# A change to a kernel

A Trainium2 kernel in Tile. Each change is traced through the code before it is run; then its result is given, and at the end why.

## The inputs

From the reference program:

~~~python
D_MODEL = 2048
BATCH = 1
SEQ = 512
DEPTH = 1
CHUNK = 64
N_PREV = 8
N_BAND = N_PREV + 1
MEM_LEN = 256
HEAD_DIM = 128
W_A = 512
CONV_WIDTH = 3
H_B = 8
W_B = H_B * HEAD_DIM
H_M = 4
W_M = H_M * HEAD_DIM
N_BRANCH = 3
MAX_REL = 256
EPS = 1e-6
SPLIT_SIZES = (W_A, W_A, W_A, W_A,
               W_B, W_B, W_B, W_B,
               W_M, W_M,
               D_MODEL, D_MODEL, D_MODEL)
N_IN = sum(SPLIT_SIZES)
kernel_name = "hybrid_gated_conv_chunkattn_memory"
_drawn_inputs = setup_inputs
def setup_inputs(seed: int = 0) -> dict:
    key = jax.random.key(seed)
    ks = jax.random.split(key, 20)
    f32 = jnp.float32
    nrm = lambda k, shape, scale: jax.random.normal(k, shape, f32) * scale
    return {
        "x": nrm(ks[0], (BATCH, SEQ, D_MODEL), 1.0),
        "mem": nrm(ks[1], (BATCH, MEM_LEN, D_MODEL), 1.0),
        "norm_g": 1.0 + nrm(ks[2], (DEPTH, D_MODEL), 0.02),
        "w_in": nrm(ks[3], (DEPTH, D_MODEL, N_IN), D_MODEL ** -0.5),
        "b_gate": nrm(ks[4], (DEPTH, N_BRANCH, D_MODEL), 0.02),
        "conv_w": nrm(ks[5], (DEPTH, CONV_WIDTH, W_A), CONV_WIDTH ** -0.5),
        "q_norm_g": 1.0 + nrm(ks[6], (DEPTH, HEAD_DIM), 0.02),
        "k_norm_g": 1.0 + nrm(ks[7], (DEPTH, HEAD_DIM), 0.02),
        "rel_table": nrm(ks[8], (DEPTH, 2 * MAX_REL + 1, H_B), 0.5),
        "mem_norm_g": 1.0 + nrm(ks[9], (DEPTH, D_MODEL), 0.02),
        "w_mem_kv": nrm(ks[10], (DEPTH, D_MODEL, 2 * W_M), D_MODEL ** -0.5),
        "mq_norm_g": 1.0 + nrm(ks[11], (DEPTH, HEAD_DIM), 0.02),
        "mk_norm_g": 1.0 + nrm(ks[12], (DEPTH, HEAD_DIM), 0.02),
        "w_branch_a": nrm(ks[13], (DEPTH, W_A, D_MODEL), W_A ** -0.5),
        "w_branch_b": nrm(ks[14], (DEPTH, W_B, D_MODEL), W_B ** -0.5),
        "w_branch_m": nrm(ks[15], (DEPTH, W_M, D_MODEL), W_M ** -0.5),
        "w_out": nrm(ks[16], (DEPTH, D_MODEL, D_MODEL), (2.0 * DEPTH * D_MODEL) ** -0.5),
    }
def setup_inputs(seed=0):
    import zlib
    import numpy as np
    out = dict(_drawn_inputs(seed))
    spreads = {}
    factors = {'norm_g': 5.846,
     'b_gate': 8.0,
     'q_norm_g': 64.0,
     'k_norm_g': 64.0,
     'rel_table': 35.968,
     'mem_norm_g': 64.0,
     'mq_norm_g': 64.0,
     'mk_norm_g': 64.0}
    for name, (base, spread) in spreads.items():
        noise = np.random.default_rng([zlib.crc32(name.encode()), seed]).standard_normal(out[name].shape)
        drawn = base * np.exp(spread * noise) if base else spread * noise
        out[name] = __import__('jax').numpy.asarray(drawn.astype(out[name].dtype))
    for name, factor in factors.items():
        out[name] = (out[name] * factor).astype(out[name].dtype)
    return out
~~~

## The kernel

This version passes the check below. Parts that the changes do not touch are left out, as marked.

~~~python
import heapq
from contextlib import ExitStack
import numpy as np
import concourse.bass as bass
import concourse.tile as tile
from concourse import mybir
from concourse.masks import make_identity
from concourse._compat import with_exitstack
F32 = mybir.dt.float32
F32R = mybir.dt.float32r
AF = mybir.ActivationFunctionType
ALU = mybir.AluOpType
AX = mybir.AxisListType
PSUM = bass.MemoryType.PSUM
P = 128
D = 2048
S = 512
MEM = 256
NK = D // P
NT = S // P
NMT = MEM // P
DH = 128
HB = 8
HM = 4
KB = 2
EPS = 1e-6
NEG = -1.0e30
ZLEN = 639
A_B, A_C, A_X, A_Z = 0, 512, 1024, 1536
C_Q, C_K, C_V, C_BZ = 2048, 3072, 4096, 5120
C_MQ, C_MZ = 6144, 6656
G_A, G_B, G_M = 7168, 9216, 11264
class Engine:
    def __init__(self, tc, engine):
        self.tc, self.engine, self.last = tc, engine, None
    def __getattr__(self, op):
        def call(*args, **kwargs):
            ins = getattr(self.engine, op)(*args, **kwargs)
            if self.last is not None:
                dep = mybir.DependencyInfo(mybir.DependencyClass.NoSync, mybir.DependencyReason.DATA)
                self.tc.add_manual_dep(ins.ins, self.last, dep, reason="in order")
            self.last = ins.ins.name
            return ins
        return call
class Step:
    def __init__(self, mm, split=None):
        self.mm, self.split = mm, split
        self.loads, self.adds, self.post = [], [], []
@with_exitstack
def trunk_layer(ctx: ExitStack, tc, x, mem, gx, gm, w_in, w_kv, bg, cw, hg, relz, w_a, w_b, w_m, w_o, out):
    nc = tc.nc
    PE, ACT, DVE = Engine(tc, nc.tensor), Engine(tc, nc.scalar), Engine(tc, nc.vector)
# ... lines 53 to 62 stand in the diff
    ident = cst.tile([P, P], F32, name="ident")
    make_identity(nc, ident)
    mhalf = cst.tile([P, 8], F32, name="mhalf")
    DVE.memset(mhalf, -0.5)
    gm_sb = cst.tile([P, NK], F32, name="gm_sb")
    gx_sb = cst.tile([P, NK], F32, name="gx_sb")
# ... lines 69 to 80 stand in the diff
        return psp.tile(list(shape), F32, tag="ps", name=name)
    steps, later, todo, at = [], [], [], {}
    clock, seq, budget = [0], [0], [0.0]
    LOAD, SPLIT, TASK = 6, 2, 1.35
    def after(n, fn):
        seq[0] += 1
        heapq.heappush(later, (clock[0] + n, seq[0], fn))
    def at_step(i, fn):
        at.setdefault(i, []).append(fn)
    def task(cost, fn):
        todo.append((cost, fn))
    def run_steps():
        for i in range(-LOAD, len(steps)):
            clock[0] = i
            if i + LOAD < len(steps):
                for fn in steps[i + LOAD].loads:
                    fn()
            if i >= 0:
# ... lines 99 to 123 left out
    def rstd_of(ss, n, scale, name, r=None):
# ... lines 125 to 142 left out
        DVE.tensor_reduce(ss, ss4, axis=AX.X, op=ALU.add)
        return rstd_of(ss, 1, 1.0 / D, name, r)
    def split(hi, lo, f):
        ACT.copy(hi, f)
        DVE.tensor_tensor(lo, f, hi.bitcast(F32), op=ALU.subtract)
# ... lines 148 to 152 left out
    def load(src, name):
        raw = raw_tile(f"raw_{name}")
        SP.dma_start(raw, src.rearrange("(k p) n -> p k n", p=P))
        return raw
    def products(banks, w, acts, first, last, cont=False):
        whi, wlo = w
        for kk in range(KB):
            for t, ps in enumerate(banks):
                hi, lo = acts(kk, t)
                for i, (l, r) in enumerate(((hi, whi), (hi, wlo), (lo, whi))):
                    PE.matmul(ps, l, r[:, kk, :], start=first and kk == 0 and i == 0,
                              stop=last and kk == KB - 1 and i == 2, skip_group_check=cont)
    def slab(name, src, nk, act, nt, done):
        state = {}
        n = nk // KB
        for c in range(n):
            def do_load(c=c):
                state["raw", c] = load(src[c * KB * P:(c + 1) * KB * P, :], f"{name}_{c}")
            def do_split(c=c):
                state["w", c] = split_w(state["raw", c], f"{name}_{c}")
            def mm(c=c):
                if c == 0:
                    state["ps"] = [bank(f"ps_{name}_{t}") for t in range(nt)]
                products(state["ps"], state["w", c], lambda kk, t: act(c * KB + kk, t), c == 0, c == n - 1)
            st = Step(mm, do_split)
            st.loads.append(do_load)
# ... lines 179 to 187 stand in the diff
        def loader(b, kh, nh, c):
# ... lines 189 to 200 stand in the diff
            if p == "P1":
                if bias is None:
                    cs["a"] = cs["b"] = new("pa")
                    for t in range(2):
                        ACT.copy(cs["a"][t], b[t])
                else:
                    cs["a"], cs["b"] = new("pa"), new("pb")
                    for t in range(2):
                        DVE.tensor_tensor(cs["a"][t], b[t], bias_of(0), op=ALU.add)
                        DVE.tensor_tensor(cs["b"][t], b[t], bias_of(1), op=ALU.add)
            if p == "P5":
                cs["f"] = new("pf")
                for t in range(2):
                    DVE.tensor_tensor(cs["f"][t], b[t], cs["b"][t], op=ALU.add)
            if p == "P6":
                cs["e"] = new("pe") if bias is None else cs["b"]
                for t in range(2):
                    DVE.tensor_tensor(cs["e"][t], b[t], cs["b"][t], op=ALU.add)
# ... lines 219 to 222 left out
            if p == "P7":
                for t in range(2):
                    DVE.tensor_tensor(cs["f"][t], b[t], cs["f"][t], op=ALU.add)
                done(1, 2, cs["f"])
            if p == "P2":
                cs["g"] = new("pg")
                for t in range(2):
                    DVE.tensor_tensor(cs["g"][t], b[t], cs["a"][t], op=ALU.add)
                done(0, 0, cs["g"])
            if p == "P4":
                for t in range(2):
                    DVE.tensor_tensor(cs["a"][t], b[t], cs["a"][t], op=ALU.add)
                done(0, 2, cs["a"])
        for p in ORDER:
            for c in range(n):
                def do_split(p=p, c=c):
                    st8["w", p, c] = split_w(raw[source[p], c], f"{name}_{p}_{c}")
                def mm(p=p, c=c):
                    k = key[p]
# ... lines 242 to 248 stand in the diff
                    products(ps[k], st8["w", p, c], acts, opens and c == 0, c == n - 1, not opens)
                st = Step(mm, do_split)
                if c == n - 1:
                    st.post.append(lambda p=p: evac(p))
                steps.append(st)
# ... lines 254 to 275 stand in the diff
            piece(mraw[t], mem, t, j)
    first_loads(0)
    def mem_piece(t, k4):
        if not mT:
            for i in range(2):
                mT.append(slot(4 + i, f"mT{i}", (P, 8, MEM)))
        pt = bank(f"pt_mem{t}_{k4}", (P, 4, P))
        for j in range(4):
            PE.transpose(pt[:, j, :], mraw[t][:, k4, j * P:(j + 1) * P], ident)
        j = (k4 % 2) * 4
        DVE.tensor_tensor(mT[k4 // 2][:, j:j + 4, t * P:(t + 1) * P], pt,
                          gm_sb[:, 4 * k4:4 * k4 + 4].unsqueeze(2).broadcast_to([P, 4, P]), op=ALU.mult)
    def mem_rstd(t):
        row_rstd(squares(mraw[t], f"mem{t}"), f"mem{t}", rm[t])
    def heads_out(name, cells, t0, gcol, dst):
        st = {}
        n = len(cells)
        def sq(i, h2):
            if "ss" not in st:
                st["ss"] = sml.tile([P, 8], F32, tag="ss8", name=f"ss_{name}{t0}")
            for h in (2 * h2, 2 * h2 + 1):
                ACT.activation(junk[:, :DH], cells[i][:, h * DH:(h + 1) * DH], AF.Square,
                               accum_out=st["ss"][:, 4 * i + h:4 * i + h + 1])
        def rstd():
            st["r"] = rstd_of(st["ss"][:, :4 * n], 4 * n, 1.0 / DH, f"{name}{t0}")
        def scale(i):
            for h in range(4):
                hs = cells[i][:, h * DH:(h + 1) * DH]
                ACT.mul(hs, hs, st["r"][:, 4 * i + h:4 * i + h + 1])
        def turn(i):
            pt = bank(f"pq_{name}{t0 + i}", (P, 4, P))
            for h in range(4):
                PE.transpose(pt[:, h, :], cells[i][:, h * DH:(h + 1) * DH], ident)
            qt = cell(f"qt_{name}{t0 + i}", (P, 4, P))
            ACT.mul(qt, pt, gcol)
            after(2, lambda: SP.dma_start(dst(t0 + i), qt))
        for i in range(n):
            task(0.9, lambda i=i: sq(i, 0))
            task(0.9, lambda i=i: sq(i, 1))
        task(2.7, rstd)
        for i in range(n):
            task(1.1, lambda i=i: scale(i))
# ... lines 318 to 324 stand in the diff
        for c in range(NK // KB):
            for half in range(2):
                def do_load(c=c, half=half):
                    st["raw", c, half] = load(w_kv[c * KB * P:(c + 1) * KB * P, half * S:(half + 1) * S], f"kv{half}_{c}")
                def mm(c=c, half=half):
                    if c == 0:
                        st["ps"][half] = [bank(f"ps_kv{half}_{t}") for t in range(NMT)]
                    for k in range(c * KB, (c + 1) * KB):
                        for t, ps in enumerate(st["ps"][half]):
                            PE.matmul(ps, mT[k // 8][:, k % 8, t * P:(t + 1) * P], st["raw", c, half][:, k % KB, :],
                                      start=k == 0, stop=k == NK - 1)
                s = Step(mm)
                s.loads.append(do_load)
                if c == NK // KB - 1:
                    def post(half=half):
                        cells = []
                        for t in range(NMT):
                            kv = cell(f"kv{half}_{t}")
# ... lines 343 to 349 stand in the diff
                steps.append(s)
    kv_steps()
    for j in range(1, 4):
        steps[j - 1].loads.append(lambda j=j: first_loads(j))
    steps[2].loads.append(lambda: [SP.dma_start(d, s) for d, s in ((gx_sb, gx), (hg_sb, hg), (cw_sb, cw))])
    for i in range(16):
        steps[3 + i // 2].loads.append(lambda i=i: piece(xraw[i // 4], x, i // 4, i % 4))
    for k4 in range(4):
        at_step((-3, 0, 3, 5)[k4], lambda k4=k4: [mem_piece(t, k4) for t in range(NMT)])
    for t in range(NMT):
        at_step(9 + t, lambda t=t: mem_rstd(t))
    at_step(5, lambda: DVE.tensor_scalar_mul(qg, hg_sb, float(DH) ** -0.5))
    class Blocks:
        def __init__(self, pre, slots, place):
            self.pre, self.slots, self.place, self.at, self.part = pre, slots, place, {}, {}
# ... lines 365 to 371 stand in the diff
                self.part[key] = slot(self.place[key], name, (P, 8, MEM))
            return self.part[key][:, 4 * i:4 * i + 4, :]
        def split(self, b, i, key):
            if b not in self.at:
                self.at[b] = [slot(n, f"{self.pre}{b}_{w}", (P, 8, MEM), F32R)
                              for n, w in zip(self.slots[b], ("hi", "lo"))]
            rows = slice(4 * i, 4 * i + 4)
            split(self.at[b][0][:, rows, :], self.at[b][1][:, rows, :], self.f(key, i))
        def combine(self, d, a, b, op, i):
            DVE.tensor_tensor(self.f(d, i), self.f(a, i), self.f(b, i), op=op)
        def do(self, what, i):
            if what == "s1":
                self.combine("S12", (0, 1), (1, 1), ALU.add, i)
            elif what == "s2":
                self.combine("S12", "S12", (0, 0), ALU.subtract, i)
            elif what == "s4":
                self.combine("S4", (1, 0), "S12", ALU.subtract, i)
            elif what == "s3":
                self.combine((0, 1), (0, 0), (0, 1), ALU.subtract, i)
            else:
                key = {"A11": (0, 0), "S1": "S12", "S2": "S12", "S4": "S4", "S3": (0, 1), "A12": (1, 0), "A22": (1, 1)}
# ... lines 393 to 399 stand in the diff
            if j % 2:
                ACT.mul(xraw[t][:, j, :], xraw[t][:, j, :], r)
            else:
                DVE.tensor_scalar_mul(xraw[t][:, j, :], xraw[t][:, j, :], r)
    def x_turn(t, k4):
        pt = bank(f"pt_x{t}_{k4}", (P, 4, P))
        for j in range(4):
            PE.transpose(pt[:, j, :], xraw[t][:, k4, j * P:(j + 1) * P], ident)
        DVE.tensor_tensor(H.f((k4 // 2, t // 2), k4 % 2)[:, :, (t % 2) * P:(t % 2 + 1) * P], pt,
                          gx_sb[:, 4 * k4:4 * k4 + 4].unsqueeze(2).broadcast_to([P, 4, P]), op=ALU.mult)
    for t in range(NT):
        b = 2 + 2 * t
        at_step(b, lambda t=t: x_norm(t))
        at_step(b + 1, lambda t=t: [x_turn(t, 0), x_turn(t, 1)])
        at_step(b + 2, lambda t=t: [x_turn(t, 2), x_turn(t, 3)])
    for i in range(2):
        for n, what in ((6 + i, "A11"), (8 + i, "A12"), (11, "s1"), (12, "s3"), (13, "S3"), (14, "S1"), (15, "s2"),
                        (16, "s4"), (17 + i, "S4"), (19 + i, "S2"), (22 + i, "A22")):
            at_step(n, lambda i=i, what=what: H.do(what, i))
    def w_pair(src, c0, c1=None):
        cols = (c0, c0 + S if c1 is None else c1)
        def w(kh, nh, c):
# ... lines 422 to 461 stand in the diff
        pt = bank(f"pt_{name}", (P, 4, P))
        for j in range(4):
            PE.transpose(pt[:, j, :], c[:, j * P:(j + 1) * P], ident)
        put(pt)
    def conv():
        for j in range(4):
            u = uT[j // 2][:, j % 2, :]
            y = cell(f"cv{j}")
            ACT.mul(y, u, cw_sb[:, 2, j:j + 1])
            DVE.scalar_tensor_tensor(y[:, 1:], u[:, :S - 1], cw_sb[:, 1, j:j + 1], y[:, 1:], ALU.mult, ALU.add)
            DVE.scalar_tensor_tensor(y[:, 2:], u[:, :S - 2], cw_sb[:, 0, j:j + 1], y[:, 2:], ALU.mult, ALU.add)
# ... lines 473 to 479 stand in the diff
        turned(c, f"u{t}", put)
        if t == NT - 1:
            task(1.5, conv)
    def cx_done(half, t0, cells):
        for i, c in enumerate(cells):
            t = t0 + i
            if half:
                kept["x", t] = c
            else:
                def go(t=t, c=c):
                    DVE.tensor_mul(c, c, kept["x", t])
                    task(0.8, lambda: u_turn(t, c))
                task(0.1, go)
    def w_turn(t, c):
        def put(pt):
            wt = cell(f"wt{t}", (P, 4, P))
            ACT.copy(wt, pt)
            after(2, lambda: SP.dma_start(wt_d[:, :, t * P:(t + 1) * P], wt))
        turned(c, f"w{t}", put)
    def bz_conv_done(half, t0, cells):
        for i, c in enumerate(cells):
            t = t0 + i
            if half:
                kept["z", t] = c
                task(0.7, lambda c=c: silu(c, "az"))
            else:
                def go(t=t, c=c):
                    DVE.tensor_mul(c, c, kept["z", t])
                    task(0.8, lambda: w_turn(t, c))
                task(0.1, go)
    pair("cx", H.left, w_pair(w_in, A_C, A_X), cx_done)
# ... lines 511 to 648 stand in the diff
            ts = slice(t * P, (t + 1) * P)
# ... lines 650 to 656 stand in the diff
        g = {}
        s0 = len(steps)
        def get_g():
# ... lines 660 to 665 stand in the diff
                    mg[n] = slot(M_SLOT[n], f"mg{n}")
                DVE.tensor_tensor(mg[n][:, t, :], ps, g[t], op=ALU.mult)
                return
            DVE.tensor_tensor(g[t], ps, g[t], op=ALU.mult)
            DVE.tensor_tensor(mg[n][:, t, :], mg[n][:, t, :], g[t], op=ALU.add)
# ... lines 671 to 679 stand in the diff
            PE.transpose(pt[:, j, :], mg[n][:, t, j * P:(j + 1) * P], ident)
        ACT.copy(M.f((n // 2, t // 2), n % 2)[:, :, (t % 2) * P:(t % 2 + 1) * P], pt)
    n_c = len(steps)
    for n in range(4):
        branch("a", n, w_a, 4, ("ya",), True, None)
# ... lines 685 to 691 stand in the diff
        at_step(n_o + n, lambda what=what, i=i: M.do(what, i))
    def out_pair(i):
        xs = {}
        def done(half, t0, cells):
            ns = slice((2 * i + half) * S, (2 * i + half + 1) * S)
            for k, c in enumerate(cells):
                ts = slice((t0 + k) * P, (t0 + k + 1) * P)
                xr = xs.pop((half, t0 + k))
                DVE.tensor_tensor(c, c, xr, op=ALU.add)
                SP.dma_start(out[ts, ns], c)
        def get_x(half, t0):
            ns = slice((2 * i + half) * S, (2 * i + half + 1) * S)
            for t in (t0, t0 + 1):
# ... lines 705 to 711 stand in the diff
        out_pair(i)
    run_steps()
def kernel(x, mem, norm_g, w_in, b_gate, conv_w, q_norm_g, k_norm_g, rel_table,
           mem_norm_g, w_mem_kv, mq_norm_g, mk_norm_g, w_branch_a, w_branch_b, w_branch_m, w_out):
    import concourse.bacc as bacc
    from concourse.bass_utils import run_bass_kernel_spmd as run
    def cols(v, n):
        return np.ascontiguousarray(np.asarray(v).reshape(n, P).T)
    rev = np.asarray(rel_table)[0, ::-1, :].T
    relz = np.concatenate([np.repeat(rev[:, :1], 255, axis=1), rev[:, :384]], axis=1)
    ins = {
        "x": np.asarray(x)[0],
        "mem": np.asarray(mem)[0],
        "gx": cols(norm_g, NK),
        "gm": cols(mem_norm_g, NK),
        "w_in": np.asarray(w_in)[0],
        "w_kv": np.asarray(w_mem_kv)[0],
# ... lines 729 to 738 left out
    arrays, args = {}, []
    for name, a in ins.items():
        a = np.ascontiguousarray(a)
        arrays[f"in_{name}"] = a
        args.append(nc.dram_tensor(f"in_{name}", a.shape, mybir.dt.from_np(a.dtype), kind="ExternalInput").ap())
    args.append(nc.dram_tensor("out_y", (S, D), F32, kind="ExternalOutput").ap())
# ... lines 745 to 748 left out
~~~

## The check

Each version is built for the chip and then run in the instruction-level simulator with its race detector on. The run must end, and the outputs must be finite and agree with the reference within bounds. A version can fail by a data race, a semaphore race, a deadlock, NaN or inf, wrong values, a read of memory that it has not written, or a refusal by the build. The simulator fills memory that was never written with NaN and refuses most reads of bytes that still belong to an earlier tile. Tile gives a tile its slot at its first write; tiles of one tag take their slots in the order in which the code first writes them, while other ready work may be reordered; a deadlock over slots is found when the kernel is built. The race detector takes semaphore waits and drains, with what follows from them, as order. Queue order serves between TensorE's matmuls and transposes, except in the row-tile case below; on another engine it does not order a compute instruction's write after an earlier compute instruction's read, whatever the distance. It also counts as data races, when nothing orders them, two engines on one PSUM bank and 32-partition quadrant, reads included; two matmuls from different row tiles of one tiling mode into one bank and quadrant; and two Pool instructions in which different Q7 cores both read or both write the same 16 partitions, the cores being counted from each operand's start partition. A wait on an engine's compute instruction covers its earlier compute instructions. Most reads of SBUF or PSUM bytes last written under another tensor's name are refused, padding included.

## Change 1, to the kernel above

~~~diff
--- before.py
+++ after.py
@@ -53,10 +53,10 @@
     POOL, SP = Engine(tc, nc.gpsimd), Engine(tc, nc.sync)
     cst = ctx.enter_context(tc.tile_pool(name="cst", bufs=1))
     big = ctx.enter_context(tc.tile_pool(name="big", bufs=1))
-    ring = ctx.enter_context(tc.tile_pool(name="ring", bufs=12))
+    ring = ctx.enter_context(tc.tile_pool(name="ring", bufs=10))
     wst = ctx.enter_context(tc.tile_pool(name="wst", bufs=3))
-    cel = ctx.enter_context(tc.tile_pool(name="cel", bufs=12))
-    two = ctx.enter_context(tc.tile_pool(name="two", bufs=2))
+    cel = ctx.enter_context(tc.tile_pool(name="cel", bufs=10))
+    hds = ctx.enter_context(tc.tile_pool(name="hds", bufs=1))
     sml = ctx.enter_context(tc.tile_pool(name="sml", bufs=3))
     psp = ctx.enter_context(tc.tile_pool(name="psp", bufs=8, space=PSUM))
     dram = ctx.enter_context(tc.tile_pool(name="dram", bufs=1, space=bass.MemoryType.DRAM))
@@ -69,12 +69,14 @@
     cw_sb = cst.tile([P, 3, 4], F32, name="cw_sb")
     hg_sb = cst.tile([P, 4], F32, name="hg_sb")
     qg = cst.tile([P, 4], F32, name="qg")
-    junk = cst.tile([P, S], F32, name="junk")
+    junk = cst.tile([P, S], mybir.dt.bfloat16, name="junk")
     rm = [cst.tile([P, 1], F32, name=f"rm{t}") for t in range(NMT)]
     def slot(i, name, shape=(P, 4, S), dtype=F32):
         return big.tile(list(shape), dtype, tag=f"s{i}", name=name)
     def cell(name, shape=(P, S)):
         return cel.tile(list(shape), F32, tag="c", name=name)
+    def wide(name, shape=(P, 2, S)):
+        return hds.tile(list(shape), F32, tag="pp", name=name, bufs=2)
     def raw_tile(name, shape=(P, KB, S)):
         return ring.tile(list(shape), F32, tag="raw", name=name)
     def bank(name, shape=(P, S)):
@@ -179,9 +181,9 @@
             if c == n - 1:
                 st.post.append(lambda: [done(t, state["ps"][t]) for t in range(nt)])
             steps.append(st)
-    ORDER = ("P1", "P5", "P6", "P3", "P7", "P2", "P4")
+    ORDER = ("P1", "P5", "P6", "P7", "P3", "P2", "P4")
     LEFT = {"P1": "A11", "P5": "S1", "P6": "S2", "P3": "S4", "P7": "S3", "P2": "A12", "P4": "A22"}
-    def pair(name, left, w, done, bias=None):
+    def pair(name, left, w, done, bias=None, pool=()):
         n = NK // 2 // KB
         s0 = len(steps)
         raw, ps, cs, st8 = {}, {}, {}, {}
@@ -189,12 +191,13 @@
             def fn():
                 raw[b, c] = load(w(kh, nh, c), f"{name}_{b}{c}")
             return fn
-        def sub(dst, a, b, c):
-            return lambda: DVE.tensor_tensor(raw[dst, c], raw[a, c], raw[b, c], op=ALU.subtract)
+        def sub(what, dst, a, b, c):
+            eng = POOL if what in pool else DVE
+            return lambda: eng.tensor_tensor(raw[dst, c], raw[a, c], raw[b, c], op=ALU.subtract)
         source = {"P1": "11", "P5": "11", "P6": "11", "P3": "22", "P7": "12", "P2": "21", "P4": "21"}
         key = {"P1": "X", "P5": "Z", "P6": "Y", "P3": "Z", "P7": "Y", "P2": "V", "P4": "Y"}
         def bias_of(i):
-            return st8["bias"][:, i, :]
+            return st8["bias"][i]
         def evac(p):
             b = ps[key[p]]
             new = lambda what: [cell(f"{what}_{name}{t}") for t in range(2)]
@@ -242,7 +245,7 @@
                     if k not in ps:
                         ps[k] = [bank(f"ps{k}_{name}_{t}") for t in range(2)]
                     hi, lo = left(LEFT[p])
-                    opens = p in ("P1", "P5", "P6", "P2")
+                    opens = p in ("P1", "P5", "P2", "P6")
                     def acts(kk, t):
                         kt, ts = c * KB + kk, slice(t * P, (t + 1) * P)
                         return hi[:, kt, ts], lo[:, kt, ts]
@@ -254,22 +257,23 @@
         for c in range(n):
             steps[s0 + c].loads.append(loader("11", 0, 0, c))
             steps[s0 + 1 + c].loads.append(loader("12", 0, 1, c))
-            steps[s0 + 7 + c].loads.append(loader("22", 1, 1, c))
-            steps[s0 + 19 + c].loads.append(loader("21", 1, 0, c))
-            steps[s0 + c].adds.append(sub("11", "12", "11", c))
-            steps[s0 + 5 + c].adds.append(sub("11", "22", "11", c))
-            steps[s0 + (10, 12, 14, 16)[c]].adds.append(sub("12", "22", "12", c))
-            steps[s0 + (20, 21, 22, 24)[c]].adds.append(sub("21", "21", "11", c))
+            steps[s0 + 6 + c].loads.append(loader("22t", 1, 1, c))
+            steps[s0 + 14 + c].loads.append(loader("22", 1, 1, c))
+            steps[s0 + 18 + c].loads.append(loader("21", 1, 0, c))
+            steps[s0 + c].adds.append(sub("T1", "11", "12", "11", c))
+            steps[s0 + 5 + c].adds.append(sub("T2", "11", "22t", "11", c))
+            steps[s0 + 5 + c].adds.append(sub("T3", "12", "22t", "12", c))
+            steps[s0 + (20, 21, 22, 24)[c] - (1 if "T4" in pool else 0)].adds.append(sub("T4", "21", "21", "11", c))
         if bias is not None:
             def load_bias():
                 st8["bias"] = bias()
-            steps[s0].loads.append(load_bias)
-    S_OF = {"A11": (0, 1), "A12": (10, 11), "S3": (2, 3), "S1": (6, 8), "S4": (7, 12), "S2": (4, 5), "A22": (9, 13)}
+            at_step(s0 - 2, load_bias)
+    S_OF = {"A11": (0, 1), "S1": (2, 3), "S2": (4, 5), "S4": (6, 7), "S3": (8, 9), "A12": (10, 11), "A22": (12, 13)}
     def piece(dst, src, t, j):
         SP.dma_start(dst[:, j, :], src[t * P:(t + 1) * P, j * S:(j + 1) * S])
     SP.dma_start(gm_sb, gm)
-    mraw = [slot(2 + t, f"mem{t}") for t in range(NMT)]
-    xraw = [slot((13, 9, 8, 6)[t], f"x{t}") for t in range(NT)]
+    mraw = [slot(8 + t, f"mem{t}") for t in range(NMT)]
+    xraw = [slot((13, 12, 3, 2)[t], f"x{t}") for t in range(NT)]
     mT = []
     def first_loads(j):
         for t in range(NMT):
@@ -318,7 +322,7 @@
         for i in range(n):
             task(1.0, lambda i=i: turn(i))
     mk_d = dram.tile([P, HM, MEM], F32, name="mk_d")
-    mv_d = dram.tile([P, NMT, S], F32, name="mv_d")
+    v_d = dram.tile([P, HB + HM, NT, DH], F32, name="v_d")
     mk_c = []
     def kv_steps():
         st = {"ps": {}}
@@ -343,7 +347,7 @@
                             ACT.mul(kv, st["ps"][half][t], rm[t])
                             cells.append(kv)
                             if half:
-                                after(2, lambda t=t, kv=kv: SP.dma_start(mv_d[:, t, :], kv))
+                                after(2, lambda t=t, kv=kv: SP.dma_start(v_d[:, HB:, t, :], kv.rearrange("p (h d) -> p h d", d=DH)))
                         if not half:
                             heads_out("mk", cells, 0, hg_sb[:, 3:4], lambda t: mk_d[:, :, t * P:(t + 1) * P])
                     s.post.append(post)
@@ -365,7 +369,7 @@
         def f(self, key, i):
             if key == (1, 1):
                 if key not in self.part:
-                    self.part[key] = [two.tile([P, 4, MEM], F32, tag="b", name=f"{self.pre}f_11{j}") for j in range(2)]
+                    self.part[key] = [wide(f"{self.pre}f_11{j}", (P, 4, MEM)) for j in range(2)]
                 return self.part[key][i]
             if key not in self.part:
                 name = self.pre + "f_" + "".join(map(str, key))
@@ -393,7 +397,7 @@
                 self.split(what, i, key[what])
         def left(self, b):
             return self.at[b]
-    H = Blocks("h", S_OF, {(0, 0): 12, (0, 1): 13, (1, 0): 7, "S12": 9, "S4": 13})
+    H = Blocks("h", S_OF, {(0, 0): 7, (0, 1): 13, (1, 0): 6, "S12": 12, "S4": 13})
     def x_norm(t):
         r = row_rstd(squares(xraw[t], f"x{t}"), f"x{t}")
         for j in range(4):
@@ -422,40 +426,42 @@
             r = (kh * NK // 2 + c * KB) * P
             return src[r:r + KB * P, cols[nh]:cols[nh] + S]
         return w
-    q_d = dram.tile([P, HB, S], F32, name="q_d")
-    k_d = dram.tile([P, HB, S], F32, name="k_d")
-    v_d = dram.tile([P, NT, 2 * S], F32, name="v_d")
-    z_d = dram.tile([P, NT, 2 * S], F32, name="z_d")
+    qk_d = dram.tile([P, HB, 2, S], F32, name="qk_d")
     mq_d = dram.tile([P, HM, S], F32, name="mq_d")
-    mz_d = dram.tile([P, NT, S], F32, name="mz_d")
+    z_d = dram.tile([P, HB + HM, NT, DH], F32, name="z_d")
+    yo_d = dram.tile([P, HB + HM, NT, DH], F32, name="yo_d")
     y_d = dram.tile([P, 4, S], F32, name="y_d")
     wt_d = dram.tile([P, 4, S], F32, name="wt_d")
     g_d = [dram.tile([P, NT, D], F32, name=f"g_d{b}") for b in "abm"]
     def spill(dst, cells, t0, n=2):
         for i, c in enumerate(cells):
-            after(n, lambda i=i, c=c: SP.dma_start(dst(t0 + i), c))
-    def qk_done(name, gcol, d):
+            after(n, lambda i=i, c=c: SP.dma_start(dst(t0 + i), by_head(c)))
+    def of_heads(d, h0, t):
+        return d[:, h0:h0 + 4, t, :]
+    def by_head(c):
+        return c.rearrange("p (h d) -> p h d", d=DH)
+    def qk_done(name, gcol, i):
         def done(half, t0, cells):
-            heads_out(f"{name}{half}", cells, t0, gcol, lambda t: d[:, 4 * half:4 * half + 4, t * P:(t + 1) * P])
+            heads_out(f"{name}{half}", cells, t0, gcol, lambda t: qk_d[:, 4 * half:4 * half + 4, i, t * P:(t + 1) * P])
         return done
     def silu(c, name):
         sg = cell(f"sg_{name}")
         ACT.activation(sg, c, AF.Sigmoid)
         DVE.tensor_mul(c, c, sg)
     def v_done(half, t0, cells):
-        spill(lambda t: v_d[:, t, half * S:(half + 1) * S], cells, t0)
+        spill(lambda t: of_heads(v_d, 4 * half, t), cells, t0)
     def silu_out(cells, t0, dst, name):
         for i, c in enumerate(cells):
-            task(0.7, lambda i=i, c=c: [silu(c, name), after(2, lambda: SP.dma_start(dst(t0 + i), c))])
+            task(0.7, lambda i=i, c=c: [silu(c, name), after(2, lambda: SP.dma_start(dst(t0 + i), by_head(c)))])
     def bz_done(half, t0, cells):
-        silu_out(cells, t0, lambda t: z_d[:, t, half * S:(half + 1) * S], "bz")
+        silu_out(cells, t0, lambda t: of_heads(z_d, 4 * half, t), "bz")
     def mqz_done(half, t0, cells):
         if half:
-            silu_out(cells, t0, lambda t: mz_d[:, t, :], "mz")
+            silu_out(cells, t0, lambda t: of_heads(z_d, HB, t), "mz")
         else:
             heads_out("mq", cells, t0, qg[:, 2:3], lambda t: mq_d[:, :, t * P:(t + 1) * P])
-    pair("q", H.left, w_pair(w_in, C_Q), qk_done("q", qg[:, 0:1], q_d))
-    pair("k", H.left, w_pair(w_in, C_K), qk_done("k", hg_sb[:, 1:2], k_d))
+    pair("q", H.left, w_pair(w_in, C_Q), qk_done("q", qg[:, 0:1], 0))
+    pair("k", H.left, w_pair(w_in, C_K), qk_done("k", hg_sb[:, 1:2], 1))
     pair("v", H.left, w_pair(w_in, C_V), v_done)
     kept, uT = {}, []
     def turned(c, name, put):
@@ -473,7 +479,7 @@
             after(3, lambda j=j, y=y: SP.dma_start(y_d[:, j, :], y))
     def u_turn(t, c):
         if not uT:
-            uT.extend(two.tile([P, 2, S], F32, tag="b", name=f"uT{i}") for i in range(2))
+            uT.extend(wide(f"uT{i}") for i in range(2))
         def put(pt):
             for i in range(2):
                 ACT.copy(uT[i][:, :, t * P:(t + 1) * P], pt[:, 2 * i:2 * i + 2, :])
@@ -511,138 +517,124 @@
     pair("bz", H.left, w_pair(w_in, C_BZ), bz_done)
     pair("mqz", H.left, w_pair(w_in, C_MQ), mqz_done)
     pair("az", H.left, w_pair(w_in, A_B, A_Z), bz_conv_done)
+    n_g = len(steps)
     def gate_pair(br, i, gc):
         bi = "abm".index(br)
         def bias():
-            b = two.tile([P, 2, S], F32, tag="b", name=f"bg_{br}{i}")
-            row = bg[bi:bi + 1, i * 2 * S:(i + 1) * 2 * S]
-            SP.dma_start(b, row.broadcast_to([P, 2 * S]).rearrange("p (a n) -> p a n", a=2))
+            b = [cell(f"bg_{br}{i}_{j}") for j in range(2)]
+            for j in range(2):
+                c0 = (2 * i + j) * S
+                SP.dma_start(b[j], bg[bi:bi + 1, c0:c0 + S].broadcast_to([P, S]))
             return b
         def done(half, t0, cells):
             for k, c in enumerate(cells):
-                task(0.7, lambda k=k, c=c: [
-                    ACT.activation(c, c, AF.Sigmoid),
-                    after(1, lambda: SP.dma_start(g_d[bi][:, t0 + k, (2 * i + half) * S:(2 * i + half + 1) * S], c))])
-        pair(f"g{br}{i}", H.left, w_pair(w_in, gc + 2 * S * i), done, bias)
+                after(1, lambda k=k, c=c: SP.dma_start(
+                    g_d[bi][:, t0 + k, (2 * i + half) * S:(2 * i + half + 1) * S], c))
+        pair(f"g{br}{i}", H.left, w_pair(w_in, gc + 2 * S * i), done, bias, ("T3", "T4"))
     for br, gc in (("a", G_A), ("b", G_B), ("m", G_M)):
         for i in range(2):
             gate_pair(br, i, gc)
     n_h = len(steps)
-    att = {}
-    LAG_T, LAG_V = 2, 4
-    def fetch(i, name, src, shape):
-        att[name] = slot(i, name, shape)
-        SP.dma_start(att[name], src)
-    def fetches():
-        for g in range(2):
-            s = 4 * g
-            hs, cs = slice(4 * g, 4 * g + 4), slice(g * S, (g + 1) * S)
-            yield (s, f"q{g}", q_d[:, hs, :], (P, 4, S))
-            yield (s + 1, f"k{g}", k_d[:, hs, :], (P, 4, S))
-            yield (s + 2, f"v{g}", v_d[:, :, cs], (P, NT, S))
-            yield (s + 3, f"z{g}", z_d[:, :, cs], (P, NT, S))
-        yield (8, "mq", mq_d[:, :, :], (P, 4, S))
-        yield (9, "mk", mk_d[:, :, :], (P, 4, MEM))
-        yield (10, "mv", mv_d[:, :, :], (P, NMT, S))
-        yield (11, "mz", mz_d[:, :, :], (P, NT, S))
-    for i, args in enumerate(fetches()):
-        at_step(n_h - 24 + (0, 0, 4, 4, 8, 8, 12, 12, 16, 16, 20, 20)[i], lambda args=args: fetch(*args))
-    def bias_of(h):
-        bias = cell(f"bias{h}")
-        skew = dram.tile([P, ZLEN], F32, tag="skew", name=f"skew{h}", bufs=2)
-        SP.dma_start(skew, relz[h:h + 1, :].broadcast_to([P, ZLEN]))
-        SP.dma_start(bias, bass.AP(tensor=skew.tensor, offset=skew.offset + 127, ap=[[ZLEN - 1, P], [1, S]]))
-        DVE.memset(bias[0:64, S - 64:], NEG)
-        return bias
-    units = [("b", h, t) for h in range(HB) for t in range(NT)] + [("m", h, t) for h in range(HM) for t in range(NT)]
+    units = [(h, t) for h in range(HB + HM) for t in range(NT)]
+    EVERY, LAG_T, LAG_V = 3, 2, 4
+    hd = {}
     live = {}
-    bias_h = {}
-    def operands(kind, h):
-        g, j = h // 4, h % 4
-        if kind == "b":
-            return att[f"q{g}"][:, j, :], att[f"k{g}"][:, j, :], att[f"v{g}"], att[f"z{g}"]
-        return att["mq"][:, j, :], att["mk"][:, j, :], att["mv"], att["mz"]
+    def take_qk(h):
+        qk = hds.tile([P, 2, S], F32, tag="qk", name=f"qk{h}")
+        if h < HB:
+            ACT.dma_start(qk, qk_d[:, h, :, :])
+            bias = hds.tile([P, S], F32, tag="bias", name=f"bias{h}")
+            skew = dram.tile([P, ZLEN], F32, tag="skew", name=f"skew{h}", bufs=2)
+            ACT.dma_start(skew, relz[h:h + 1, :].broadcast_to([P, ZLEN]))
+            ACT.dma_start(bias, bass.AP(tensor=skew.tensor, offset=skew.offset + 127, ap=[[ZLEN - 1, P], [1, S]]))
+            DVE.memset(bias[0:64, S - 64:], NEG)
+            hd["bias", h] = bias
+        else:
+            ACT.dma_start(qk[:, 0, :], mq_d[:, h - HB, :])
+            ACT.dma_start(qk[:, 1, :MEM], mk_d[:, h - HB, :])
+        hd["qk", h] = qk
+    def take_v(h):
+        n = NT if h < HB else NMT
+        v = hds.tile([P, NT, DH], F32, tag="v", name=f"v{h}")
+        z = hds.tile([P, NT, DH], F32, tag="z", name=f"z{h}", bufs=2)
+        ACT.dma_start(v[:, :n, :], v_d[:, h, :n, :])
+        ACT.dma_start(z, z_d[:, h, :, :])
+        hd["v", h], hd["z", h] = v, z
     def scores(u):
-        kind, h, t = units[u]
-        n = (t + 1) * P if kind == "b" else MEM
-        qT, kT, _, _ = operands(kind, h)
-        ps = bank(f"psc_{kind}{u}")
-        PE.matmul(ps[:, :n], qT[:, t * P:(t + 1) * P], kT[:, :n], start=True, stop=True)
-        p = cell(f"p_{kind}{u}")
+        h, t = units[u]
+        n = (t + 1) * P if h < HB else MEM
+        qk = hd["qk", h]
+        ps = bank(f"psc{u}")
+        PE.matmul(ps[:, :n], qk[:, 0, t * P:(t + 1) * P], qk[:, 1, :n], start=True, stop=True)
+        pp = wide(f"p{u}")
+        p = pp[:, 0, :n]
         nm = sml.tile([P, 1], F32, tag="nm", name=f"nm{u}")
         rs = sml.tile([P, 1], F32, tag="rs", name=f"rs{u}")
-        if kind == "b":
-            DVE.tensor_tensor_reduce(p[:, :n], ps[:, :n], bias_h[h][:, S - n:], -1.0, 3.0e38, ALU.add, ALU.min, nm)
-            ACT.activation(p[:, :n], p[:, :n], AF.Exp, bias=nm, scale=-1.0, accum_out=rs)
+        if h < HB:
+            DVE.tensor_tensor_reduce(p, ps[:, :n], hd["bias", h][:, S - n:], -1.0, 3.0e38, ALU.add, ALU.min, nm)
+            ACT.activation(p, p, AF.Exp, bias=nm, scale=-1.0, accum_out=rs)
         else:
             DVE.tensor_reduce(nm, ps[:, :n], axis=AX.X, op=ALU.max, negate=True)
-            ACT.activation(p[:, :n], ps[:, :n], AF.Exp, bias=nm, accum_out=rs)
-        live[u] = {"p": p, "rs": rs, "n": n}
+            ACT.activation(p, ps[:, :n], AF.Exp, bias=nm, accum_out=rs)
+        live[u] = (pp, rs, n)
+        if t == NT - 1 and h + 1 < HB + HM:
+            take_qk(h + 1)
     def turn(u):
-        kind, h, t = units[u]
-        L = live[u]
-        ri = sml.tile([P, 1], F32, tag="ri", name=f"ri{u}", bufs=6)
-        DVE.reciprocal(ri, L["rs"])
-        pt = bank(f"ptp_{kind}{u}")
-        for kt in range(L["n"] // P):
-            PE.transpose(pt[:, kt * P:(kt + 1) * P], L["p"][:, kt * P:(kt + 1) * P], ident)
-        pT = cell(f"pT_{kind}{u}")
-        ACT.copy(pT[:, :L["n"]], pt[:, :L["n"]])
-        L.update(ri=ri, pT=pT)
+        pp, rs, n = live[u]
+        pt = bank(f"ptp{u}")
+        for kt in range(n // P):
+            PE.transpose(pt[:, kt * P:(kt + 1) * P], pp[:, 0, kt * P:(kt + 1) * P], ident)
+        DVE.reciprocal(rs, rs)
+        ACT.copy(pp[:, 1, :n], pt[:, :n])
     def values(u):
-        kind, h, t = units[u]
-        L, j = live.pop(u), h % 4
-        _, _, v, z = operands(kind, h)
-        js, nt = slice(j * DH, (j + 1) * DH), L["n"] // P
-        po = bank(f"po_{kind}{u}", (P, DH))
-        for kt in range(nt):
-            PE.matmul(po, L["pT"][:, kt * P:(kt + 1) * P], v[:, kt, js], start=(kt == 0), stop=(kt == nt - 1))
-        DVE.scalar_tensor_tensor(z[:, t, js], po, L["ri"], z[:, t, js], ALU.mult, ALU.mult)
-    ysp = {}
-    def y_turn(name, z, t, a, b):
+        h, t = units[u]
+        pp, rs, n = live.pop(u)
+        v, z = hd["v", h], hd["z", h]
+        po = bank(f"po{u}", (P, DH))
+        for kt in range(n // P):
+            PE.matmul(po, pp[:, 1, kt * P:(kt + 1) * P], v[:, kt, :], start=(kt == 0), stop=(kt == n // P - 1))
+        DVE.scalar_tensor_tensor(z[:, t, :], po, rs, z[:, t, :], ALU.mult, ALU.mult)
+        if t == NT - 1:
+            after(1, lambda: ACT.dma_start(yo_d[:, h, :, :], z))
+            if h + 1 < HB + HM:
+                take_v(h + 1)
+    at_step(n_g - 3, lambda: [take_qk(0), take_v(0)])
+    for u in range(len(units)):
+        i = n_g + EVERY * u
+        at_step(i, lambda u=u: scores(u))
+        at_step(i + LAG_T, lambda u=u: turn(u))
+        at_step(i + LAG_V, lambda u=u: values(u))
+    ysp, yin = {}, {}
+    def y_in(name, h0, a):
+        yin[name] = slot(a, f"{name}_in", (P, 4, NT, DH))
+        SP.dma_start(yin[name], yo_d[:, h0:h0 + 4, :, :])
+    def y_turn(name, t, a, b):
         if name not in ysp:
             ysp[name] = (slot(a, f"{name}_hi", dtype=F32R), slot(b, f"{name}_lo", dtype=F32R))
         pt = bank(f"pt_{name}{t}", (P, 4, P))
         for j in range(4):
-            PE.transpose(pt[:, j, :], z[:, t, j * DH:(j + 1) * DH], ident)
+            PE.transpose(pt[:, j, :], yin[name][:, j, t, :], ident)
         ts = slice(t * P, (t + 1) * P)
         hi, lo = ysp[name][0][:, :, ts], ysp[name][1][:, :, ts]
         ACT.copy(hi, pt)
         DVE.tensor_tensor(lo, pt, hi.bitcast(F32), op=ALU.subtract)
-    def att_step(u):
-        def mm():
-            if u < len(units):
-                kind, h, t = units[u]
-                if kind == "b" and t == 0:
-                    for k in ((0, 1) if h == 0 else (h + 1,)):
-                        if k < HB:
-                            bias_h[k] = bias_of(k)
-                scores(u)
-            if 0 <= u - LAG_T < len(units):
-                turn(u - LAG_T)
-            if 0 <= u - LAG_V < len(units):
-                values(u - LAG_V)
-        return mm
-    ends = {16: ("yb0", "z0", 12, 13), 32: ("yb1", "z1", 0, 1), 48: ("ym", "mz", 2, 3)}
-    for u in range(len(units) + LAG_V):
-        st = Step(att_step(u))
-        e = u - LAG_V + 1
-        if e in ends:
-            name, z, a, b = ends[e]
-            st.post.append(lambda name=name, z=z, a=a, b=b: [
-                after(1 + t // 2, lambda t=t: y_turn(name, att[z], t, a, b)) for t in range(NT)])
-        steps.append(st)
-    def ya_of():
-        ysp["ya"] = (slot(4, "ya_hi", dtype=F32R), slot(5, "ya_lo", dtype=F32R))
-        for i in range(2):
-            a, b = raw_tile(f"yT{i}"), raw_tile(f"wT{i}")
-            SP.dma_start(a, y_d[:, 2 * i:2 * i + 2, :])
-            SP.dma_start(b, wt_d[:, 2 * i:2 * i + 2, :])
-            def go(i=i, a=a, b=b):
-                DVE.tensor_mul(a, a, b)
-                split(ysp["ya"][0][:, 2 * i:2 * i + 2, :], ysp["ya"][1][:, 2 * i:2 * i + 2, :], a)
-            after(6 + 2 * i, go)
-    at_step(n_h + 40, ya_of)
+    for name, h0, s_in, n, a, b in (("yb0", 0, 0, -20, 2, 3), ("yb1", 4, 1, -16, 4, 5), ("ym", HB, 0, -12, 6, 7)):
+        at_step(n_h + (n - 4 if name != "ym" else n - 1), lambda name=name, h0=h0, s_in=s_in: y_in(name, h0, s_in))
+        for t in range(NT):
+            at_step(n_h + n + t, lambda name=name, t=t, a=a, b=b: y_turn(name, t, a, b))
+    yc = {}
+    def ya_in():
+        yc["y"], yc["w"] = slot(1, "yT"), slot(0, "wT")
+        SP.dma_start(yc["y"], y_d[:, :, :])
+        SP.dma_start(yc["w"], wt_d[:, :, :])
+        ysp["ya"] = (slot(8, "ya_hi", dtype=F32R), slot(9, "ya_lo", dtype=F32R))
+    def ya_of(i):
+        a = yc["y"][:, 2 * i:2 * i + 2, :]
+        DVE.tensor_mul(a, a, yc["w"][:, 2 * i:2 * i + 2, :])
+        split(ysp["ya"][0][:, 2 * i:2 * i + 2, :], ysp["ya"][1][:, 2 * i:2 * i + 2, :], a)
+    at_step(n_h - 8, ya_in)
+    for i in range(2):
+        at_step(n_h - 4 + i, lambda i=i: ya_of(i))
     def act_y(names):
         def act(k, t):
             hi, lo = ysp[names[k // 4]]
@@ -650,7 +642,7 @@
             return hi[:, k % 4, ts], lo[:, k % 4, ts]
         return act
     mg = {}
-    M_SLOT = (6, 7, 8, 9)
+    M_SLOT = (10, 11, 12, 13)
     def branch(br, n, src, nk, names, first, end):
         bi = "abm".index(br)
         ns = slice(n * S, (n + 1) * S)
@@ -660,6 +652,9 @@
             for t in range(NT):
                 g[t] = cell(f"g_{br}{n}_{t}")
                 SP.dma_start(g[t], g_d[bi][:, t, ns])
+        def sigmoid():
+            for t in range(NT):
+                ACT.activation(g[t], g[t], AF.Sigmoid)
         def done(t, ps):
             if first:
                 if t == 0:
@@ -671,9 +666,10 @@
             if end is not None:
                 after(1, lambda: end(n, t))
         slab(f"w{br}{n}", src[:, ns], nk, act_y(names), NT, done)
-        steps[s0 + 1].loads.append(get_g)
-    M = Blocks("m", {"A11": (4, 5), "S1": (0, 1), "S2": (12, 13), "S4": (2, 3), "S3": (10, 7), "A12": (9, 8),
-                     "A22": (6, 11)}, {(0, 0): 10, (0, 1): 11, (1, 0): 6, "S12": 7, "S4": 8})
+        at_step(len(steps) - 4, get_g)
+        at_step(len(steps) - 2, sigmoid)
+    M = Blocks("m", {"A11": (8, 9), "S1": (2, 3), "S2": (4, 5), "S4": (6, 7), "S3": (0, 13), "A12": (11, 1),
+                     "A22": (10, 12)}, {(0, 0): 0, (0, 1): 1, (1, 0): 10, "S12": 11, "S4": 12})
     def m_turn(n, t):
         pt = bank(f"pt_m{n}_{t}", (P, 4, P))
         for j in range(4):
@@ -685,7 +681,7 @@
         branch("m", n, w_m, HM, ("ym",), False, None)
         branch("b", n, w_b, HB, ("yb0", "yb1"), False, m_turn)
     n_o = len(steps)
-    for n, what, i in ((-7, "A11", 0), (-6, "A11", 1), (-2, "s1", 0), (1, "S1", 0), (1, "s1", 1), (1, "S1", 1),
+    for n, what, i in ((-7, "A11", 0), (-6, "A11", 1), (-2, "s1", 0), (1, "s1", 1), (1, "S1", 0), (1, "S1", 1),
                        (3, "s2", 0), (3, "s2", 1), (4, "s4", 0), (4, "S2", 0), (5, "s4", 1), (5, "S2", 1),
                        (7, "S4", 0), (8, "S4", 1), (10, "s3", 0), (10, "s3", 1), (11, "S3", 0), (12, "S3", 1),
                        (14, "A12", 0), (15, "A12", 1), (18, "A22", 0), (19, "A22", 1)):
@@ -705,7 +701,7 @@
                 xs[half, t] = cell(f"xr{i}")
                 SP.dma_start(xs[half, t], x[t * P:(t + 1) * P, ns])
         s0 = len(steps)
-        pair(f"o{i}", M.left, w_pair(w_o, 2 * S * i), done)
+        pair(f"o{i}", M.left, w_pair(w_o, 2 * S * i), done, pool=("T3", "T4"))
         for n, args in ((15, (1, 0)), (19, (1, 2)), (23, (0, 0)), (27, (0, 2))):
             steps[s0 + n].loads.append(lambda args=args: get_x(*args))
     for i in range(2):
~~~

### Trace

1. The hunks in order.
 - Pools: `ring` and `cel` go from 12 to 10 buffers; `two` is replaced by `hds`.
 - `junk` becomes bf16; `wide` is added (tag `pp`, 2 buffers).
 - `ORDER` swaps P7 and P3; `pair` gains `pool`, so T3/T4 may run on Pool.
 - `bias_of` indexes a list; `opens` is reordered.
 - The loaders gain a "22t" copy and a second "22"; the subtractions move.
 - `S_OF` and the slots of `mem`, `x` and `H` change.
 - `mv_d` is merged into `v_d`; `q_d`/`k_d` become `qk_d`, and `z_d`/`yo_d` are per head.
 - Gates spill without the sigmoid; their bias rows use two cells.
 - Attention moves from its own steps into the gate steps. `y_in`, `y_turn` and `ya_of` are placed at steps before `n_h`.
 - `M_SLOT`, the `M` slots, `get_g` and `sigmoid` move; the out pairs use Pool.

2. Sizes. Ring and cell together lose 2*4 KiB + 2*2 KiB = 12 KiB. `hds` holds pp 2*4, qk 4, bias 2, v 2 and z 2*2 = 20 KiB, where `two` held 2*4 = 8 KiB. `junk` shrinks by 1 KiB. Net growth is about -1 KiB, so space is no question.

3. Does P7 before P3 break the sums? P5 opens Z and P6 opens Y. P7 continues Y (P6+P7) and adds `cs["f"]`, made at P5. P3 continues Z. Neither result uses the other's bank. P4 on Y sees P6+P7+P4, as before. The printed evacuations survive the swap; the P3 evacuation lies in left-out lines.

4. Raw weights. T3, `raw["12"] = raw["22t"] - raw["12"]`, is traced at 5+c, while T1 reads "12" at c. P7 (steps 12..15) reads it after T3. P3 (16..19) reads the "22" loaded for step 14+c. T4 at (20,21,22,24)[c], or one earlier, rewrites "21" before P4 at 24+c but close to P2 at 20+c. Its exact order within a step depends on left-out lines. This `tensor_tensor` subtract on Pool with SBUF operands is legal; of the memories, the Trainium skill's GPSIMD page bars only PSUM.

5. H slots at start.
 - x0 (13) is turned at steps 3,4; `(0,1)` takes 13 at 7.
 - x1 (12) is turned at 5,6; S12 takes 12 at 11.
 - mem (8,9) is last read at 10; S3 takes it at 13.
 - x3/x2 (2,3) end at 10; S1 comes at 14.
 - `(1,0)`/`(0,0)` (6,7) are last read at 16 and 15; S4 comes at 17.
 - mT (4,5) ends at 15; S2 comes at 19.
 - S12/S4 parts (12,13) end at 20 and 18; A22 comes at 22.
 Every first write follows the last reader.

6. Cells in the out pair: a 2, f 2, e 2, `xr(1,0)` 2 (loaded at clock 9) and `xr(1,2)` 2 (clock 13) make exactly 10. P7 pops `(1,2)` at step 15, after its load at clock 13. No shortage, and no missing key.

7. Attention. Unit u runs at n_g+3u, turns at +2 and takes values at +4. `p{u+2}` comes at +6, after the values of u, so two `pp` buffers suffice. The last values fall at n_g+145. The gates take 6*28 = 168 steps, so n_h = n_g+168. `y_in` of yb0 is at n_h-24 = n_g+144, reading heads 0..3, already written. ym's is at n_h-13 = n_g+155, after head 11's store at about 146.

8. Slots before n_h. The last gate pair has s0 = n_h-28, which gives:
 - P1 -28..-25 on A11 (0,1)
 - P5 -24..-21 on S1 (2,3)
 - P6 -20..-17 on S2 (4,5)
 - P7 -16..-13 on S3 (8,9)
 - P3 -12..-9 on S4 (6,7)
 - P2 -8..-5 on A12, P4 -4..-1 on A22.
 Against these: yb0_in in slot 0 at -24, after P1; yb0 into (2,3) at -20, after P5; yb1 into (4,5) at -16, after P6. These three fit.

9. ym: the table has `("ym", HB, 0, -12, 6, 7)`, so `y_turn("ym", 0, 6, 7)` runs at clock n_h-12. It writes `ym_hi` in tag s6 and `ym_lo` in tag s7, each of one buffer. Those tags belong to `hS4_hi` and `hS4_lo`, set by `"S4": (6, 7)`. Does H still read them? P3 of gm1 reads them through `left("S4")` in steps -12, -11, -10 and -9. The first write of `ym_hi` must therefore await the release, which follows the matmuls of step -9.

10. Can those matmuls run while the write waits? `ACT.copy(hi, pt)` is the first write. `Engine` chains each ACT instruction after the previous one, so everything ACT is given later stands behind it. With `SPLIT` = 2, the weights of step -9 are split at clock -11, later than clock -12 whatever the place of `at` inside a step. `split` is `ACT.copy(hi, f)` followed by a DVE subtract. `split_w` is left out, but its hi/lo pair fits this helper. DVE is blocked in the same way: `DVE.tensor_tensor(lo, ...)` of y_turn waits for slot 7, the S4 lo that the third product of each step reads.
 The cycle is: `ym_hi` copy -> release of `hS4_hi` -> matmul of step -9 -> its `whi` -> ACT copy behind the `ym_hi` copy. The transposes of y_turn need only banks and do not break it. `Engine` permits no split of step -9 issued earlier in ACT's order.

11. Remaining places. ya goes to (8,9) at -4, while S3 ended at -13. wT in slot 0 at -8 follows ym_in's last turn at -9. `M_SLOT` 10..13 is first written after n_h, when A12 and A22 are finished. M's A11 in (8,9) at n_o-7 follows the a branches. `get_g` holds at most 8 cells. These close.

12. Weighing. The ym slots collide with an operand that P3 still reads for four steps, and the forced engine order closes the loop on every schedule. The one reservation is the unprinted `split_w`. The forecast is a slot deadlock found at the build.

Verdict before the run: it deadlocks (chance of passing: 7 in 100).

### Result

The version deadlocked.

~~~text
DeadlockException: Deadlock detected!
Tile ym_hi_9015 (needed by I-9022, InstTensorCopy from kernel.py::38) is waiting for a slot of tag 's6' of pool 'big' (bufs=1); all of that tag's slots are held by hS4_hi_627.
Tile wT_9118 (needed by I-9120, InstDMACopy from kernel.py::38) is waiting for a slot of tag 's0' of pool 'big' (bufs=1); all of that tag's slots are held by ym_in_8997.
If the tiles on a line above must be live at the same time, raise bufs= for their tag or give some of them another tag.
  line 741, in kernel: with tile.TileContext(nc) as tc:
~~~

## Trying a fix

Steps 9 and 10 of the trace found this fault. `ym_hi_9015`, wanting tag s6, is the copy placed at n_h-12, and the holder `hS4_hi_627` is the operand that P3 reads until n_h-9. The second line, `wT_9118` behind `ym_in_8997` on s0, follows from it: the turns that free `ym_in` are stuck.

~~~diff
--- before.py
+++ after.py
@@ -619,5 +619,5 @@
         ACT.copy(hi, pt)
         DVE.tensor_tensor(lo, pt, hi.bitcast(F32), op=ALU.subtract)
-    for name, h0, s_in, n, a, b in (("yb0", 0, 0, -20, 2, 3), ("yb1", 4, 1, -16, 4, 5), ("ym", HB, 0, -12, 6, 7)):
+    for name, h0, s_in, n, a, b in (("yb0", 0, 0, -20, 2, 3), ("yb1", 4, 1, -16, 4, 5), ("ym", HB, 0, -12, 8, 9)):
         at_step(n_h + (n - 4 if name != "ym" else n - 1), lambda name=name, h0=h0, s_in=s_in: y_in(name, h0, s_in))
         for t in range(NT):
@@ -628,5 +628,5 @@
         SP.dma_start(yc["y"], y_d[:, :, :])
         SP.dma_start(yc["w"], wt_d[:, :, :])
-        ysp["ya"] = (slot(8, "ya_hi", dtype=F32R), slot(9, "ya_lo", dtype=F32R))
+        ysp["ya"] = (slot(6, "ya_hi", dtype=F32R), slot(7, "ya_lo", dtype=F32R))
     def ya_of(i):
         a = yc["y"][:, 2 * i:2 * i + 2, :]
@@ -669,5 +669,5 @@
         at_step(len(steps) - 4, get_g)
         at_step(len(steps) - 2, sigmoid)
-    M = Blocks("m", {"A11": (8, 9), "S1": (2, 3), "S2": (4, 5), "S4": (6, 7), "S3": (0, 13), "A12": (11, 1),
+    M = Blocks("m", {"A11": (6, 7), "S1": (2, 3), "S2": (4, 5), "S4": (8, 9), "S3": (0, 13), "A12": (11, 1),
                      "A22": (10, 12)}, {(0, 0): 0, (0, 1): 1, (1, 0): 10, "S12": 11, "S4": 12})
     def m_turn(n, t):
~~~

Slots 8 and 9 are free after P7 at n_h-13, so `ym` fits at -12; slots 6 and 7 are free after -9, so `ya` fits at -4. `wT` keeps its place behind the last `ym` turn. M's `A11` then follows `ya` at n_o-7, and `S4` follows `ym`, last read at n_o-5, at n_o+7. Sizes stay equal. The remaining risk is a fault hidden later, in the branches or the out pairs, where cells reach their limit of 10. Chance of passing: 79 in 100.

The patched version passed the check.

The run confirms that the three edits together remove the build deadlock; the patched version was not run on a chip. The patch cures the fault. `ym` keeps its turns at `n_h`-12..-9 beside P3, so no overlap and no part of the change is given up. No run tested a hunk alone.

## Why change 1 failed

The deciding rule joins Tile's slots to the code's order: a tag with `bufs=1` gives its slot to the next tile only after the last reader of the old one, while `Engine` keeps each engine's instructions in program order. A first write placed before that reader can hold back the reader's own inputs. Before the change, `ym` went to slots 2 and 3 in steps placed after all gate pairs, so no operand of `H` was still to be read.

On a chip. The build stops while the instructions are being ordered, so no program exists and nothing reaches a chip.

The trace in hindsight. Steps 9 and 10 decided it: the tag collision, then the chain from the blocked ACT copy back to the split for step -9.

Step 10 is false in one place: "The transposes of y_turn need only banks". They also read `yin[name]`, so `ym_in` stays held in s0 until they are done. Step 10 also leans on left-out lines, `split_w` and the body of `run_steps`.

The recounts in steps 2, 7 and 8 hold: -1 KiB, 168 gate steps and the P3 range. The deadlock agrees with step 10's reading of `split_w`. The doubt of step 4 about the order of T4 brought no fault: the patched version passed with those lines as they were.

To carry over. When products are reordered or other tiles are moved, and a tile takes over an operand's single-buffer tag, list the step range in which that operand is read and compare it with the step of the new tile's first write. If that write comes before the last read, check whether the last reader's inputs are issued behind it on an engine kept in program order.
